# A change to a kernel

A Trainium2 kernel in Tile. Each change is traced through the code before it is run; then its result is given, and at the end why.

## The inputs

From the reference program:

~~~python
D_MODEL = 1024
BATCH = 1
SEQ = 2048
DEPTH = 1
N_MIXERS = 2
EPS = 1e-6
GLA_HEADS = 4
GLA_DK = D_MODEL // 2 // GLA_HEADS
GLA_DV = D_MODEL // GLA_HEADS
GLA_GATE_RANK = 16
GLA_GATE_TAU = 16.0
GLA_CHUNK = 64
GLA_IN = 2 * GLA_HEADS * GLA_DK + GLA_HEADS * GLA_DV + GLA_GATE_RANK + GLA_HEADS * GLA_DV
MLA_HEADS = 8
MLA_NOPE = 128
MLA_ROPE = 64
MLA_V = D_MODEL // MLA_HEADS
MLA_Q_LORA = D_MODEL // 4
MLA_KV_LORA = D_MODEL // 8
MLA_IN = MLA_Q_LORA + MLA_KV_LORA + MLA_ROPE
MLA_SCALE = (MLA_NOPE + MLA_ROPE) ** -0.5
ROPE_THETA = 10000.0
Q_BLOCK = 128
MOE_GROUPS = 8
MOE_PER_GROUP = 8
MOE_EXPERTS = MOE_GROUPS * MOE_PER_GROUP
MOE_TOPK = 2
MOE_FF = D_MODEL // 4
MOE_BLOCK = 128
kernel_name = 'hybrid_gla_mla_hier_moe'
_drawn_inputs = setup_inputs
def setup_inputs(seed: int = 0) -> dict:
    key = jax.random.key(seed)
    ks = jax.random.split(key, 24)
    f32 = jnp.float32
    n_gla = (DEPTH + N_MIXERS - 1) // N_MIXERS
    n_mla = DEPTH // N_MIXERS
    def nrm(k, shape, fan_in):
        return jax.random.normal(k, shape, f32) * (fan_in ** -0.5)
    def gain(k, shape):
        return 1.0 + 0.1 * jax.random.normal(k, shape, f32)
    x = jax.random.normal(ks[0], (BATCH, SEQ, D_MODEL), f32)
    offsets = jax.random.randint(ks[1], (BATCH, 1), 0, 4096, dtype=jnp.int32)
    positions = offsets + jnp.arange(SEQ, dtype=jnp.int32)[None, :]
    return {
        'x': x,
        'positions': positions,
        'attn_norm': gain(ks[2], (DEPTH, D_MODEL)),
        'ffn_norm': gain(ks[3], (DEPTH, D_MODEL)),
        'final_norm': gain(ks[4], (D_MODEL,)),
        'gla_w_in': nrm(ks[5], (n_gla, D_MODEL, GLA_IN), D_MODEL),
        'gla_w_gate': nrm(ks[6], (n_gla, GLA_GATE_RANK, GLA_HEADS * GLA_DK), GLA_GATE_RANK),
        'gla_b_gate': 0.1 * jax.random.normal(ks[7], (n_gla, GLA_HEADS * GLA_DK), f32),
        'gla_out_norm': gain(ks[8], (n_gla, GLA_DV)),
        'gla_w_o': nrm(ks[9], (n_gla, GLA_HEADS * GLA_DV, D_MODEL), GLA_HEADS * GLA_DV),
        'mla_w_in': nrm(ks[10], (n_mla, D_MODEL, MLA_IN), D_MODEL),
        'mla_q_norm': gain(ks[11], (n_mla, MLA_Q_LORA)),
        'mla_w_uq': nrm(ks[12], (n_mla, MLA_Q_LORA, MLA_HEADS, MLA_NOPE + MLA_ROPE), MLA_Q_LORA),
        'mla_kv_norm': gain(ks[13], (n_mla, MLA_KV_LORA)),
        'mla_w_uk': nrm(ks[14], (n_mla, MLA_KV_LORA, MLA_HEADS, MLA_NOPE), MLA_KV_LORA),
        'mla_w_uv': nrm(ks[15], (n_mla, MLA_KV_LORA, MLA_HEADS, MLA_V), MLA_KV_LORA),
        'mla_w_o': nrm(ks[16], (n_mla, MLA_HEADS * MLA_V, D_MODEL), MLA_HEADS * MLA_V),
        'moe_w_group': nrm(ks[17], (DEPTH, D_MODEL, MOE_GROUPS), D_MODEL),
        'moe_w_expert': nrm(ks[18], (DEPTH, D_MODEL, MOE_EXPERTS), D_MODEL),
        'moe_w1': nrm(ks[19], (DEPTH, MOE_EXPERTS, D_MODEL, MOE_FF), D_MODEL),
        'moe_w3': nrm(ks[20], (DEPTH, MOE_EXPERTS, D_MODEL, MOE_FF), D_MODEL),
        'moe_w2': nrm(ks[21], (DEPTH, MOE_EXPERTS, MOE_FF, D_MODEL), MOE_FF),
    }
def setup_inputs(seed=0):
    import zlib
    import numpy as np
    out = dict(_drawn_inputs(seed))
    spreads = {}
    factors = {}
    for name, (base, spread) in spreads.items():
        noise = np.random.default_rng([zlib.crc32(name.encode()), seed]).standard_normal(out[name].shape)
        drawn = base * np.exp(spread * noise) if base else spread * noise
        out[name] = __import__('jax').numpy.asarray(drawn.astype(out[name].dtype))
    for name, factor in factors.items():
        out[name] = (out[name] * factor).astype(out[name].dtype)
    return out
~~~

## The kernel

This version passes the check below. Parts that the changes do not touch are left out, as marked.

~~~python
from collections import deque
from contextlib import ExitStack
import numpy as np
import concourse.bass as bass
import concourse.tile as tile
from concourse import mybir
from concourse._compat import with_exitstack
from concourse.masks import make_identity
F32 = mybir.dt.float32
F32R = mybir.dt.float32r
BF16 = mybir.dt.bfloat16
I32 = mybir.dt.int32
U32 = mybir.dt.uint32
AF = mybir.ActivationFunctionType
OP = mybir.AluOpType
PSUM = bass.MemoryType.PSUM
DRAM = bass.MemoryType.DRAM
S = 2048
D = 1024
NT = S // 128
NK = D // 128
H = 4
DK = 128
DV = 256
RANK = 16
TAU = 16.0
EPS = 1e-6
CH = 64
MID = 32
BLK = 512
NB = S // BLK
E = 64
FF = 256
GR = 8
# ... lines 35 to 41 stand in the diff
XBS = 3
YS = 3
MERGE = 3
CAP = 96
ROWS = CAP // 16
MORE = 128
SLOTS = CAP + MORE * ((S + 12 - CAP + MORE - 1) // MORE)
NSENT = 4 * S
ORDER = [i % GR * (E // GR) + i // GR for i in range(E)]
NTAIL = 29
LN_EXP = "natural_log_exp_and_others"
def split(nc, hi, lo, src, scale=None, eng=None):
    eng = eng or nc.vector
    if scale is None:
        nc.scalar.activation(hi, src, AF.Copy)
        eng.tensor_tensor(lo, src, hi.bitcast(F32), op=OP.subtract)
    else:
        nc.scalar.activation(hi, src, AF.Copy, scale=scale)
        eng.scalar_tensor_tensor(lo, src, scale, hi.bitcast(F32), op0=OP.mult, op1=OP.subtract)
def mm3(nc, out, x, w, start, stop):
# ... lines 62 to 71 stand in the diff
    nc.vector.tensor_tensor(t, y, y, op=OP.mult)
    nc.vector.tensor_tensor(t, t, v, op=OP.mult)
    nc.vector.tensor_scalar(t, t, -0.5, 1.5, op0=OP.mult, op1=OP.add)
    nc.vector.tensor_tensor(y, y, t, op=OP.mult)
    return y
def big_tile(big, dtype=F32R):
    return big.tile([128, D], dtype, name="big")
class Slots:
    def __init__(self):
        self.pools, self.owner = [], {}
    def add(self, pool, n):
        self.pools.append([pool, n])
    def tile(self, dtype=F32R):
        for p in self.pools:
            if p[1]:
                p[1] -= 1
                t = big_tile(p[0], dtype)
                self.owner[id(t)] = (p, t)
                return t
        raise AssertionError("no slot is free")
    def free(self, *tiles):
        for t in tiles:
            self.owner.pop(id(t))[0][1] += 1
    def room(self):
        return sum(p[1] for p in self.pools)
def phase_gla(tc, c, a, s, big, ep):
    nc = tc.nc
    with ExitStack() as ctx:
        one = ctx.enter_context(tc.tile_pool(name="g_one", bufs=1, side="right", reuse_waits="tile"))
        wk = ctx.enter_context(tc.tile_pool(name="g_wk", bufs=1, side="right", reuse_waits="tile"))
        vp = ctx.enter_context(tc.tile_pool(name="g_vp", bufs=6, side="right", reuse_waits="tile"))
        sm = ctx.enter_context(tc.tile_pool(name="g_sm", bufs=2, side="right", reuse_waits="tile"))
        ps = ctx.enter_context(tc.tile_pool(name="g_ps", bufs=1, space=PSUM, reuse_waits="tile"))
        ident = c["ident"]
        warm = ps.tile([128, BLK], F32, name="misc", bufs=2)
        for _ in range(11):
            nc.tensor.matmul(warm[:, 0:128], c["ones"], c["ones"], start=True, stop=True)
        g_attn = one.tile([128, NK], F32, name="g_attn")
        nc.scalar.dma_start(g_attn, a["attn_norm"].rearrange("(k p) -> p k", p=128), allow_slow_non_contiguous=True)
        WQ, WV, HT, halves = {}, {}, {}, {}
        def raw_wqk(h, j):
            r = big_tile(big, F32)
            nc.sync.dma_start(r, a["w_qk"][h, :, j * D:(j + 1) * D])
            return r
        def raw_wvr(h, j):
            r = big_tile(big, F32)
            nc.sync.dma_start(r, a["w_vr"][h, :, j * D:(j + 1) * D])
            return r
        def split_w(raw, first, width, store, h, parts=None, eng=None):
            if (h, first, width) not in halves:
                halves[h, first, width] = big_tile(big), big_tile(big)
            hi, lo = halves[h, first, width]
            for i in parts or range(D // width):
                sl = slice(i * width, (i + 1) * width)
                split(nc, hi[:, sl], lo[:, sl], raw[:, sl], g_attn[:, first + i:first + i + 1], eng)
                store[h, first + i] = (hi[:, sl], lo[:, sl])
        def raw_x(b, j):
            r = big_tile(big, F32)
            nc.sync.dma_start(r, a["xT"][b, :, j * D:(j + 1) * D])
            return r
        def split_x(b, j, raw, eng=None):
            hi, lo = big_tile(big), big_tile(big)
            split(nc, hi, lo, raw, eng=eng)
            HT[0, b, j] = (hi, lo)
        def store_x(b, j):
            hi, lo = HT[0, b, j]
            nc.sync.dma_start(s["hT"][b, j, 0], hi.bitcast(F32))
            nc.sync.dma_start(s["hT"][b, j, 1], lo.bitcast(F32))
        def load_x(h, b, j):
            hi, lo = big_tile(big), big_tile(big)
            nc.sync.dma_start(hi.bitcast(F32), s["hT"][b, j, 0])
            nc.sync.dma_start(lo.bitcast(F32), s["hT"][b, j, 1])
            HT[h, b, j] = (hi, lo)
        rx = {}
        def pieces(src, n):
            r = big_tile(big, F32)
            w = D // n
            return r, [lambda i=i: nc.sync.dma_start(r[:, i * w:(i + 1) * w], src[:, i * w:(i + 1) * w]) for i in range(n)]
        def split_half(b, j, raw, i):
            if i == 0:
                HT[0, b, j] = big_tile(big), big_tile(big)
            hi, lo = HT[0, b, j]
            sl = slice(i * BLK, (i + 1) * BLK)
            split(nc, hi[:, sl], lo[:, sl], raw[:, sl])
        for j in range(2):
            rw, lw = pieces(a["w_qk"][0, :, j * D:(j + 1) * D], 2)
            x0, l0 = pieces(a["xT"][0, :, 2 * j * D:(2 * j + 1) * D], 2)
            x1, l1 = pieces(a["xT"][0, :, (2 * j + 1) * D:(2 * j + 2) * D], 2)
            for f in (lw[0], l0[0], l0[1], lw[1], l1[0], l1[1]):
                f()
            for i, (xr, xj) in enumerate(((x0, 2 * j), (x1, 2 * j + 1))):
# ... lines 163 to 170 left out
        wg_raw, wa_raw = setup[:, 0:H * DK], setup[:, H * DK:H * DK + NK * RANK].rearrange("p (k r) -> p k r", r=RANK)
# ... lines 172 to 175 left out
        bias = big_tile(big, F32)
        nc.gpsimd.dma_start(bias[0:1, 0:H * DK], a["b_gate"])
# ... lines 178 to 180 left out
        wa = one.tile([128, NK, NA], F32R, name="wa")
# ... lines 182 to 193 left out
        def late_setup():
            nc.vector.tensor_tensor(wa_raw, wa_raw, g_attn[:, :, None].to_broadcast([128, NK, RANK]), op=OP.mult)
            split(nc, wa[:, :, 0:RANK], wa[:, :, 32:32 + RANK], wa_raw)
            for i in (64, 96):
                nc.scalar.activation(wa[:, :, i:i + RANK], wa_raw, AF.Copy)
            nc.scalar.activation(wg, wg_raw, AF.Copy)
            nc.vector.tensor_tensor(wg[96:NA], wg_raw[96:NA], wg[96:NA].bitcast(F32), op=OP.subtract)
            both = [bias[0:1, i * H * DK:(i + 1) * H * DK] for i in range(2)]
            hi = both[1].bitcast(F32R)
            nc.scalar.activation(hi, both[0], AF.Copy)
            nc.gpsimd.dma_start(wg[NA:NA + 1, :].bitcast(F32), both[1])
            nc.vector.tensor_tensor(both[0].bitcast(F32R), both[0], both[1], op=OP.subtract)
            nc.gpsimd.dma_start(wg[NA + 1:NA + 2, :].bitcast(F32), both[0])
# ... lines 207 to 212 left out
        rs2 = one.tile([128, NT], F32, name="rs2")
        rsh = one.tile([128, NT], F32, name="rsh")
        DG = {}
        XS = {}
        def load_stats(b, t):
            XS[b, t] = sm.tile([128, D], F32, name="xs") if b else big_tile(big, F32)
            nc.sync.dma_start(XS[b, t], a["x"][b * BLK + t * 128:b * BLK + (t + 1) * 128, :])
        def square(b, t):
            if t == 0:
                XS[b] = sm.tile([128, 4], F32, name="xssq")
            if b == 0 and t > 1:
                nc.vector.scalar_tensor_tensor(XS[b, t], XS[b, t], 1.0, XS[b, t], op0=OP.mult, op1=OP.mult,
                                               accum_out=XS[b][:, t:t + 1])
            else:
                nc.scalar.activation(XS[b, t], XS[b, t], AF.Square, accum_out=XS[b][:, t:t + 1])
        def stats(b):
            ssq = XS[b]
            ln_exp()
            r = rsqrt_mean(nc, sm, ssq, D, 4, "xr")
            sl = slice(4 * b, 4 * b + 4)
# ... lines 233 to 241 left out
        def proj_a_mm(b):
            dg = DG[b]
            p = ps.tile([128, BLK], F32, name="misc", bufs=2)
            for k in range(NK):
                hi, lo = xk(0, b, k)
                nc.tensor.matmul(p[0:NA, :], wa[:, k, :], hi, start=(k == 0), stop=False)
                nc.tensor.matmul(p[0:NA, :], wa[:, k, :], lo, start=False, stop=(k == NK - 1))
            bc = ps.tile([128, BLK], F32, name="misc", bufs=2)
# ... lines 250 to 252 left out
        def proj_a_out(b):
            p, bc = PA[b]
            blk = slice(b * BLK, (b + 1) * BLK)
            r = DG[b].rearrange("p t i -> p (t i)")
            nc.scalar.activation(r, bc, AF.Copy)
            nc.vector.tensor_tensor(p[0:NA, :], p[0:NA, :], r[0:NA], op=OP.mult)
            nc.scalar.activation(aT[0:NA, blk], p[0:NA, :], AF.Copy)
            lo = slice(64, 64 + RANK)
            nc.vector.tensor_tensor(aT[lo, blk], p[lo, :], aT[lo, blk].bitcast(F32), op=OP.subtract)
        def xk(h, b, k):
            hi, lo = HT[h, b, k // 2]
            sl = slice(k % 2 * BLK, (k % 2 + 1) * BLK)
            return hi[:, sl], lo[:, sl]
        Q, K, V, GT, G = {}, {}, {}, {}, {}
        def proj_qk(n, which, k0=0, k1=NK):
            h, b = divmod(n, NB)
            if k0 == 0:
                for w in which:
                    (Q, K)[w][n] = ps.tile([128, BLK], F32, name="pq" if w == 0 else "pk")
            for k in range(k0, k1):
                for w in which:
                    o = slice(w * DK, (w + 1) * DK)
                    hi, lo = WQ[h, k]
                    mm3(nc, (Q, K)[w][n], (hi[:, o], lo[:, o]), xk(h, b, k), k == 0, k == NK - 1)
        PV = {}
        def proj_vr(n, t, k0=0, k1=NK, tag="pvr"):
            h, b = divmod(n, NB)
            if k0 == 0:
                PV[n, t] = ps.tile([128, 512], F32, name=tag, bufs=2)
            sl = slice(t * 128, (t + 1) * 128)
            for k in range(k0, k1):
                hi, lo = xk(h, b, k)
                mm3(nc, PV[n, t], (hi[:, sl], lo[:, sl]), WV[h, k], k == 0, k == NK - 1)
        def proj_vr_out(n, t):
            h, b = divmod(n, NB)
            p = PV[n, t]
            col = slice(4 * b + t, 4 * b + t + 1)
# ... lines 290 to 293 left out
            nc.scalar.activation(g, p[:, DV:], AF.Tanh, scale=rsh[:, col])
            table[0] = None
            nc.vector.scalar_tensor_tensor(g, g, 1.0, p[:, DV:], op0=OP.add, op1=OP.mult)
# ... lines 297 to 299 left out
        def gates(n):
            h, b = divmod(n, NB)
            z = ps.tile([128, BLK], F32, name="misc", bufs=2)
# ... lines 303 to 306 left out
            nc.scalar.activation(t, t, AF.Exp, scale=-1.0)
            nc.scalar.activation(t, t, AF.Ln, bias=1.0)
            nc.vector.scalar_tensor_tensor(t, z, 0.0, t, op0=OP.min, op1=OP.subtract)
            g = wk.tile([128, BLK], F32, name="gt_g")
            nc.vector.tensor_tensor_scan(g, reset, t, 0.0, OP.mult, OP.add)
            G[n] = (t, g)
        def decays(n):
# ... lines 314 to 320 left out
            dec = sm.tile([128, NC], F32, name="dec")
            dec2 = sm.tile([128, NP], F32, name="dec2")
            nc.scalar.activation(eI, g, AF.Exp, scale=1.0 / TAU)
            nc.scalar.activation(dec, gc[:, :, CH - 1], AF.Exp, scale=1.0 / TAU)
            nc.vector.tensor_tensor(t3, gc, gc[:, :, MID:MID + 1].to_broadcast([128, NC, CH]), op=OP.subtract)
            nc.scalar.activation(qA, t, AF.Exp, scale=1.0 / TAU)
            nc.scalar.activation(kA, t, AF.Exp, scale=-1.0 / TAU)
            nc.vector.tensor_tensor(t3, gc[:, :, CH - 1:CH].to_broadcast([128, NC, CH]), gc, op=OP.subtract)
            nc.scalar.activation(eS, t, AF.Exp, scale=1.0 / TAU)
# ... lines 330 to 332 left out
        def products(n):
# ... lines 334 to 341 left out
            for half, x in ((0, 0), (1, 2)):
                nc.vector.scalar_tensor_tensor(qX[:, :, x, :], q4[:, :, half, :], sc, eI4[:, :, half, :],
                                               op0=OP.mult, op1=OP.mult)
            nc.vector.tensor_tensor(qX[:, :, 1, :], qX[:, :, 2, :], decp[:, :, 0:1].to_broadcast([128, NP, CH]), op=OP.mult)
            for half, x in ((0, 2), (1, 1)):
                nc.vector.tensor_tensor(kX[:, :, x, :], k4[:, :, half, :], eS4[:, :, half, :], op=OP.mult)
# ... lines 348 to 351 left out
        KS, AT, ST, OG, SSQ = {}, {}, {}, {}, {}
        def chunk1(n, p):
            qA, kA, qX, kX, qI, dec2 = G[n]
            m = ps.tile([128, BLK], F32, name="misc", bufs=2)
            sl = slice(p * 128, (p + 1) * 128)
# ... lines 357 to 359 left out
            ks = sm.tile([128, 2, 128], F32R, name="ks")
# ... lines 361 to 364 left out
            at = sm.tile([128, 2, 128], F32R, name="at")
            split(nc, at[:, 0, :], at[:, 1, :], f)
            AT[n, p] = at
        def chunk2(n, p):
# ... lines 369 to 371 left out
            at, ks, v = AT[n, p], KS[n, p], V[n, p]
            v2 = (v[:, 0, :], v[:, 1, :])
            pd = ps.tile([128, DV], F32, name="pd")
            mm3(nc, pd, (ks[:, 0, :], ks[:, 1, :]), v2, True, True)
            po = ps.tile([128, DV], F32, name="po")
            mm3(nc, po, (at[:, 0, :], at[:, 1, :]), v2, True, first)
# ... lines 378 to 416 left out
        def init_table():
# ... lines 418 to 421 left out
            left, at = SLOTS * E // 128, 0
            while left:
                n = min(left, D // 2)
                nc.sync.dma_start(s["table"][at:at + 128 * n].rearrange("(p n) w -> p n w", p=128), v[:, 0:n, :])
                left, at = left - n, at + 128 * n
# ... lines 427 to 623 left out
        for n in range(4, N):
# ... lines 625 to 630 left out
            if not nxt:
                ep.raw_wo(range(0, 4))
                ep.load_o(0)
                ep.load_o(1)
# ... lines 635 to 654 left out
            if not nxt:
                ep.split_wo(range(0, 2), pool)
# ... lines 657 to 674 left out
            if not nxt:
                ep.split_wo(range(2, 4), pool)
# ... lines 677 to 692 left out
        ep.raw_wo(range(4, NK))
        ep.load_x(0)
        ep.load_x(1)
        pm = {0: [ps.tile([128, 512], F32, name=t) for t in ("pq", "pk")],
              1: [ps.tile([128, 512], F32, name="pvr", bufs=2) for _ in range(2)]}
        ep.mm(pm[0], 0, 0, 2)
        step()
        ep.split_wo(range(4, 6), pool)
        ep.mm(pm[0], 0, 2, 4)
        epi_b(N - 2)
        ep.mm(pm[1], 1, 0, 2)
        step()
        ep.split_wo(range(6, 7), pool)
        ep.split_wo(range(7, 8))
        ep.mm(pm[1], 1, 2, 4)
# ... lines 708 to 710 left out
        ep.mm(pm[0], 0, 4, NK)
        ep.add(pm[0], 0)
        epi_b(N - 1)
        ep.mm(pm[1], 1, 4, NK)
        ep.add(pm[1], 1)
class OutProj:
    def __init__(self, tc, a, s, slots):
        self.nc, self.a, self.s, self.slots = tc.nc, a, s, slots
        self.raw, self.w, self.o, self.x1 = {}, {}, {}, {}
    def raw_wo(self, ks):
        for k in ks:
            self.raw[k] = self.slots.tile(F32)
            self.nc.sync.dma_start(self.raw[k], self.a["w_o"][k * 128:(k + 1) * 128, :])
    def split_wo(self, ks, eng=None):
        for k in ks:
            self.w[k] = self.slots.tile(), self.slots.tile()
            split(self.nc, *self.w[k], self.raw[k], eng=eng)
            self.slots.free(self.raw[k])
    def load_o(self, t):
        self.o[t] = self.slots.tile(), self.slots.tile()
        for i, x in enumerate(self.o[t]):
            self.nc.sync.dma_start(x.bitcast(F32), self.s["oT"][t, i])
# ... lines 733 to 753 stand in the diff
    nc = tc.nc
    with ExitStack() as ctx:
        sm = ctx.enter_context(tc.tile_pool(name="r_sm", bufs=2, side="right", reuse_waits="tile"))
        ps = ctx.enter_context(tc.tile_pool(name="r_ps", bufs=1, space=PSUM, reuse_waits="tile"))
        ident = c["ident"]
        wr = one.tile([128, NK, GR + E], F32, name="wr")
        nc.scalar.dma_start(wr, a["w_router"].rearrange("(k p) r -> p k r", p=128))
        gcol = one.tile([128, NK], F32, name="gcol")
        nc.scalar.dma_start(gcol, a["ffn_norm"].rearrange("(k p) -> p k", p=128), allow_slow_non_contiguous=True)
        gff = slots.tile(F32)
        nc.sync.dma_start(gff, bass.AP(tensor=a["ffn_norm"].tensor, offset=a["ffn_norm"].offset, ap=[[0, 128], [1, D]]))
        iota = one.tile([128, 128], F32, name="iota")
        nc.gpsimd.iota(iota, pattern=[[1, 128]], base=0, channel_multiplier=0, allow_small_or_imprecise_dtypes=True)
        slot = one.tile([128, CAP], F32, name="slot")
# ... lines 768 to 771 left out
        before = one.tile([128, 128], BF16, name="before")
        nc.gpsimd.tensor_scalar(before, diff, 0.0, None, op0=OP.is_gt)
        ones = one.tile([128, 128], BF16, name="onesb")
        nc.gpsimd.memset(ones, 1.0)
        seen = one.tile([128, E], BF16, name="seen")
        nc.gpsimd.memset(seen, 0.0)
        first = one.tile([1, E], F32, name="first")
        nc.gpsimd.iota(first.rearrange("p (a b c) -> p a b c", a=GR // 4, b=4), pattern=[[0, GR // 4], [4, 4], [0, E // GR]], base=0,
                       channel_multiplier=0, allow_small_or_imprecise_dtypes=True)
        nc.gpsimd.tensor_copy(seen[0:1, :], first)
        ent = one.tile([128, NT, 2, 2], I32, name="ent")
        nc.gpsimd.iota(ent[:, :, :, 0], pattern=[[128, NT], [0, 2]], base=0, channel_multiplier=1)
        spacer = one.tile([1, 1], F32, name="spacer")
# ... lines 785 to 794 stand in the diff
        def stat(t):
# ... lines 796 to 802 stand in the diff
            add(t)
            stat(t)
            store(t)
        def norm(t):
            h, r = X[t]
# ... lines 808 to 828 stand in the diff
            mx = sm.tile([128, 2, 8], F32, name="mx")
            gi = sm.tile([128, 8], U32, name="gi")
            nc.vector.max(mx[:, 0, :], lg[:, 0:GR])
            nc.vector.max_index(gi, mx[:, 0, :], lg[:, 0:GR])
            gif = sm.tile([128, 1], F32, name="gif")
            nc.vector.tensor_copy(gif, gi[:, 0:1])
            pen = sm.tile([128, GR], F32, name="pen")
            nc.vector.tensor_scalar(pen, iota[:, :GR], gif, None, op0=OP.is_equal)
            nc.vector.tensor_scalar(pen, pen, 2 * BIG, -BIG, op0=OP.mult, op1=OP.add)
            le = sm.tile([128, E], F32, name="le")
            nc.vector.tensor_tensor(le.rearrange("p (g e) -> p g e", g=GR),
                                    lg[:, GR:].rearrange("p (g e) -> p g e", g=GR),
# ... lines 841 to 848 stand in the diff
            oh = sm.tile([128, 2, E], BF16, name="oh")
            for i in range(2):
# ... lines 851 to 864 stand in the diff
            nc.vector.tensor_scalar(p[:, 0:2], ex[:, 1, 0:2], rc[:, 1:2], None, op0=OP.mult)
            nc.vector.tensor_tensor(p[:, 2:3], p[:, 0:1], p[:, 1:2], op=OP.add)
            nc.vector.reciprocal(rc[:, 2:3], p[:, 2:3])
            nc.vector.tensor_scalar(ent[:, t, :, 1].bitcast(F32), p[:, 0:2], rc[:, 2:3], rc[:, 0:1], op0=OP.mult, op1=OP.mult)
        def place(t):
            address(t, rank(t))
            put(t)
        def rank(t):
            m, oh = R[t][:2]
            pr = ps.tile([128, 2 * E], F32, name="prk")[:, 0:E]
            nc.tensor.matmul(pr, before, m, start=True, stop=False)
            nc.tensor.matmul(pr, ones, seen, start=False, stop=True)
            pos = sm.tile([128, 2], F32, name="pos")
            pj = sm.tile([128, E], F32, name="pj")
            for i in range(2):
                nc.vector.scalar_tensor_tensor(pj, pr, 1.0, oh[:, i, :], op0=OP.mult, op1=OP.mult,
                                               accum_out=pos[:, i:i + 1])
            return pos
        ADDR = {}
        def address(t, pos):
            m, ef = R[t][0], R[t][2]
            ADDR[t] = one.tile([128, 2], I32, name=f"addr{t}") if t >= NT - MERGE else sm.tile([128, 2], I32, name="addr")
            nc.vector.scalar_tensor_tensor(ADDR[t], pos, float(E), ef, op0=OP.mult, op1=OP.add)
            nc.vector.tensor_tensor(seen, seen, m, op=OP.add)
        def put(t):
            addr = ADDR[t]
            for i in range(2):
                nc.gpsimd.memset(spacer, 0.0)
                st = nc.gpsimd.indirect_dma_start(
                    out=s["table"], out_offset=bass.IndirectOffsetOnAxis(ap=addr[:, i:i + 1], axis=0),
                    in_=ent[:, t, i, :], in_offset=None)
                for o in scat:
                    tc.declare_no_dep(st.ins, o.ins, reason="every slot is written once")
                scat.append(st)
        MG = {}
        def part(t, pos):
            oh = R[t][1]
            both = slots.tile(F32)
# ... lines 903 to 922 stand in the diff
        nc.gpsimd.iota(gone, pattern=[[128, MERGE]], base=S - 128 * MERGE - NSENT, channel_multiplier=1, allow_small_or_imprecise_dtypes=True)
        for t in (2, 3):
            ep.load_o(t)
            ep.load_x(t)
        L = NT - 1
        early = one.tile([CAP, E, 2], I32, name="early")
        nc.vector.tensor_tensor(wr, wr, gcol[:, :, None].to_broadcast([128, NK, GR + E]), op=OP.mult)
        for t in range(2):
            finish(t)
            norm(t)
        for t in range(2, L):
            tr = {2: (0,), 3: (1,)}.get(t, (t - 2, t - 1) if t == 4 else (t - 1,))
            out_proj(t, 0, 4)
            transpose(tr[0])
            out_proj(t, 4, 6)
            if len(tr) > 1:
                transpose(tr[1])
            out_proj(t, 6, NK)
            for x in tr:
                logits(x)
            if t + 2 < NT:
                ep.load_o(t + 2)
                ep.load_x(t + 2)
            for x in {2: (), 3: (0,), 4: (1,), 5: (2, 3)}.get(t, (t - 2,)):
                place(x)
            finish(t)
            if t >= 5:
                ex.fetch(min(t - 4, WIDE[0]))
            for x in tr:
                choose(x)
# ... lines 953 to 995 stand in the diff
            for t in range(NT - MERGE, NT):
                put(t)
        return rest
class Experts:
    def __init__(self, tc, a):
        self.nc, self.a = tc.nc, a
        self.slots, self.n = deque(), 0
        self.raw, self.w = {}, {}
        order = []
        for e in range(E + 1):
            order += [(e, 0), (e, 1), (e - 1, 2)]
        self.order = [x for x in order if 0 <= x[0] < E]
        self.fetched = self.done = 0
    def add(self, pool, n):
        self.slots.extend([pool] * n)
        self.n += n
    def tile(self, dtype):
        p = self.slots.popleft()
        return p.tile([128, W2], dtype, name="wide"), p
# ... lines 1015 to 1020 left out
    def split(self, e, j, late=None):
        r, p = self.raw.pop((e, j))
        (hi, ph), (lo, pl) = self.tile(F32R), self.tile(F32R)
        self.nc.scalar.activation(hi, r, AF.Copy)
# ... lines 1025 to 1029 left out
        self.w[e, j] = hi, lo, (ph, pl)
# ... lines 1031 to 1034 left out
def phase_moe(tc, c, a, s, ex, plan, rest):
    nc = tc.nc
    with ExitStack() as ctx:
        wk = ctx.enter_context(tc.tile_pool(name="m_wk", bufs=2, side="right", reuse_waits="tile"))
        ps = ctx.enter_context(tc.tile_pool(name="m_ps", bufs=1, space=PSUM, reuse_waits="tile"))
        left = ctx.enter_context(tc.tile_pool(name="wide_l", bufs=WIDE[1], side="left", reuse_waits="tile"))
        xp = ctx.enter_context(tc.tile_pool(name="m_x", bufs=1, side="left", reuse_waits="tile"))
        ex.add(left, WIDE[1])
        ident = c["ident"]
        tok = s["tok"]
        xbs = [xp.tile([128, D], F32, name=f"xb{i}") for i in range(XBS)]
        spacer = wk.tile([1, 2], F32, name="spacer2", bufs=1)
        scat = []
        XT, HID, UP, HT, PD, Y = {}, {}, {}, {}, {}, {}
        def gather(e):
            if e >= E:
                return
            if e < XBS:
                nc.gpsimd.memset(xbs[e][0:CAP, :], 0.0)
            nc.gpsimd.indirect_dma_start(
                out=xbs[e % XBS][0:CAP, :], out_offset=None, in_=s["h"],
                in_offset=bass.IndirectOffsetOnAxis(ap=tok[:, ORDER[e]:ORDER[e] + 1], axis=0),
                bounds_check=S - 1, oob_is_err=False)
        def xtrans(e):
            if e >= E:
                return
            p = ps.tile([128, NK, 128], F32, name="ptr")
            x = xbs[e % XBS]
            for k in range(NK):
                nc.tensor.transpose(p[:, k, 0:CAP], x[0:CAP, k * 128:(k + 1) * 128], ident[0:CAP, 0:CAP])
            hi, lo = (xp.tile([128, NK, CAP], F32R, name=n, bufs=2) for n in ("xhi", "xlo"))
            split(nc, hi, lo, p[:, :, 0:CAP])
            XT[e] = hi, lo
        def up(e, j):
            if j == 0:
                UP[e] = ps.tile([128, 512], F32, name="pu", bufs=2)
            hi, lo = XT[e]
            whi, wlo = ex.use(e, j)
            for i in range(4):
                k = 4 * j + i
                ws = slice(i * 512, (i + 1) * 512)
                mm3(nc, UP[e][0:CAP, :], (hi[:, k, :], lo[:, k, :]), (whi[:, ws], wlo[:, ws]), k == 0, k == NK - 1)
        def act(e):
            g = wk.tile([128, FF], F32, name="sg", bufs=1)
            nc.scalar.activation(g[0:CAP], UP[e][0:CAP, 0:FF], AF.Silu)
            HID[e] = wk.tile([128, FF], F32, name="hid")
            nc.vector.tensor_tensor(HID[e][0:CAP], g[0:CAP], UP[e][0:CAP, FF:], op=OP.mult)
        def htrans(e):
            p = ps.tile([128, 2, 128], F32, name="pht")
            for k in range(2):
                nc.tensor.transpose(p[:, k, 0:CAP], HID[e][0:CAP, k * 128:(k + 1) * 128], ident[0:CAP, 0:CAP])
            ht = wk.tile([128, 2, 2, 128], F32R, name="ht", bufs=1)
            split(nc, ht[:, 0, :, 0:CAP], ht[:, 1, :, 0:CAP], p[:, :, 0:CAP])
            HT[e] = ht
        def down_mm(e):
            PD[e] = ps.tile([128, D], F32, name="pd")
            ht, (whi, wlo) = HT[e], ex.use(e, 2)
            for k in range(2):
                for i in range(2):
                    ws = slice(k * D + i * 512, k * D + (i + 1) * 512)
                    mm3(nc, PD[e][0:CAP, i * 512:(i + 1) * 512], (ht[:, 0, k, 0:CAP], ht[:, 1, k, 0:CAP]),
                        (whi[:, ws], wlo[:, ws]), k == 0, k == 1)
        def down(e):
            Y[e] = xp.tile([128, D], F32, name="y", bufs=YS)
            nc.scalar.activation(Y[e][0:CAP, :], PD[e][0:CAP, :], AF.Copy, scale=s["gate"][:, ORDER[e]:ORDER[e] + 1])
        def scatter(e):
            st = nc.gpsimd.indirect_dma_start(
                out=s["X"], out_offset=bass.IndirectOffsetOnAxis(ap=tok[:, ORDER[e]:ORDER[e] + 1], axis=0),
                in_=Y[e][0:CAP, :], in_offset=None, bounds_check=S - 1, oob_is_err=False, compute_op=OP.add)
            for i, o in enumerate(scat):
                if i % GR != e % GR:
# ... lines 1106 to 1110 left out
        warm = ps.tile([128, 512], F32, name="pu", bufs=2)
        ex.fetch(ex.n - 4)
        for e in range(2):
            gather(e)
        ex.split(0, 0, after_gathers)
        for _ in range(WARM):
            nc.tensor.matmul(warm[:, 0:128], ident, ident, start=True, stop=True)
        ex.split(0, 1)
# ... lines 1119 to 1122 left out
        for e in range(E + 1):
# ... lines 1124 to 1133 left out
            if e + 1 < E:
                ex.split(e + 1, 0)
                ex.fetch(ex.n - PAIRS)
# ... lines 1137 to 1139 left out
            if e + 1 < E:
                ex.split(e + 1, 1)
                ex.fetch(ex.n - PAIRS)
            if live:
                ex.split(e, 2)
                ex.fetch(ex.n - PAIRS)
# ... lines 1146 to 1151 left out
def plan_more(tc, s, one):
    nc = tc.nc
    ci = one.tile([128, E], I32, name="ci")
    nc.vector.tensor_scalar(ci, s["counts"], float(MORE - 1 - CAP), None, op0=OP.add)
# ... lines 1156 to 1158 left out
    on = one.tile([128, E], F32, name="on")
    nc.vector.memset(on, 1.0)
    end = one.tile([128, E], F32, name="end")
    nc.vector.tensor_tensor_scan(end, on, more, 0.0, OP.mult, OP.add)
# ... lines 1163 to 1168 left out
    nc.vector.scalar_tensor_tensor(junk, past, 1.0, on, op0=OP.mult, op1=OP.mult, accum_out=acc[:, 0:1])
    nc.vector.scalar_tensor_tensor(junk, past, 1.0, more, op0=OP.mult, op1=OP.mult, accum_out=acc[:, 1:2])
    todo = one.tile([128, 2], I32, name="todo")
    nc.vector.tensor_scalar(todo[:, 0:1], acc[:, 0:1], float(E - 1), None, op0=OP.min)
    nc.vector.tensor_scalar(todo[:, 1:2], acc[:, 1:2], -1.0, row, op0=OP.mult, op1=OP.add)
# ... lines 1174 to 1180 left out
def phase_more(tc, c, a, s, slots):
    nc = tc.nc
    with ExitStack() as ctx:
        ps = ctx.enter_context(tc.tile_pool(name="o_ps", bufs=1, space=PSUM, reuse_waits="tile"))
# ... lines 1185 to 1191 left out
        with tc.For_i(0, n, 1) as i:
            SP = [mybir.EngineType.SP]
            e = nc.values_load(tl[0:1, bass.ds(i * 2, 1)], engines=SP, min_val=0, max_val=E - 1)
            b = nc.values_load(tl[0:1, bass.ds(i * 2 + 1, 1)], engines=SP, min_val=0, max_val=(SLOTS - CAP) // MORE - 1)
            for k in range(6):
                nc.sync.dma_start(w[k], a["w_moe"][bass.ds(e, 1), k // 2, :, k % 2 * D:(k % 2 + 1) * D].rearrange("o p f -> p (o f)"))
            nc.sync.dma_start(tab, s["table"][CAP * E:].rearrange("(b p e) w -> b p e w", p=MORE, e=E)[
# ... lines 1199 to 1202 left out
            for j in range(2):
                p = ps.tile([128, 512], F32, name="p", bufs=2)
                for k in range(4):
                    nc.tensor.transpose(p[:, k * 128:(k + 1) * 128], x[:, (4 * j + k) * 128:(4 * j + k + 1) * 128], ident)
                nc.scalar.activation(xt[:, j * 512:(j + 1) * 512], p, AF.Copy)
            pu = ps.tile([128, 512], F32, name="pu")
            for k in range(NK):
                nc.tensor.matmul(pu, xt[:, k * 128:(k + 1) * 128], w[k // 2][:, k % 2 * 512:(k % 2 + 1) * 512],
                                 start=(k == 0), stop=(k == NK - 1))
            nc.scalar.activation(hid, pu[:, 0:FF], AF.Silu)
            nc.vector.tensor_tensor(hid, hid, pu[:, FF:], op=OP.mult)
            p = ps.tile([128, 256], F32, name="pt")
            for k in range(2):
                nc.tensor.transpose(p[:, k * 128:(k + 1) * 128], hid[:, k * 128:(k + 1) * 128], ident)
            nc.scalar.activation(ht, p, AF.Copy)
            for j in range(2):
                p = ps.tile([128, 512], F32, name="p", bufs=2)
# ... lines 1220 to 1222 left out
                nc.scalar.activation(y[:, j * 512:(j + 1) * 512], p, AF.Copy, scale=tab[:, 1:2].bitcast(F32))
            nc.gpsimd.indirect_dma_start(
                out=s["X"], out_offset=bass.IndirectOffsetOnAxis(ap=tab[:, 0:1], axis=0),
                in_=y, in_offset=None, bounds_check=S - 1, oob_is_err=False, compute_op=OP.add)
        slots.free(*w, *own)
def phase_tail(tc, c, a, s, slots, gf):
    nc = tc.nc
    GRP = 4
    with ExitStack() as ctx:
        sm = ctx.enter_context(tc.tile_pool(name="t_sm", bufs=2, side="right", reuse_waits="tile"))
        junk = [slots.tile(F32) for _ in range(2)]
        X, SS, R = {}, {}, {}
        def load(t):
            X[t] = slots.tile(F32)
            nc.sync.dma_start(X[t], s["X"][t * 128:(t + 1) * 128, :])
        def square(t):
            if t % GRP == 0:
                SS[t // GRP] = sm.tile([128, GRP], F32, name="ssq")
            nc.scalar.activation(junk[t % 2], X[t], AF.Square, accum_out=SS[t // GRP][:, t % GRP:t % GRP + 1])
        def root(g):
            v = sm.tile([128, GRP], F32, name="v")
            nc.vector.tensor_scalar(v, SS[g], 1.0 / D, EPS, op0=OP.mult, op1=OP.add)
            y = sm.tile([128, GRP], F32, name="r")
            nc.scalar.activation(y, v, AF.Ln)
            nc.scalar.activation(y, y, AF.Exp, scale=-0.5)
            R[g] = v, y
        def refine(g):
            v, y = R[g]
            u = sm.tile([128, GRP], F32, name="u")
            nc.vector.tensor_tensor(u, y, y, op=OP.mult)
            nc.vector.tensor_tensor(u, u, v, op=OP.mult)
            nc.vector.tensor_scalar(u, u, -0.5, 1.5, op0=OP.mult, op1=OP.add)
            nc.vector.tensor_tensor(y, y, u, op=OP.mult)
        def norm(t):
            g, i = divmod(t, GRP)
            nc.vector.scalar_tensor_tensor(X[t], X[t], R[g][1][:, i:i + 1], gf, op0=OP.mult, op1=OP.mult)
            nc.sync.dma_start(a["out"][t * 128:(t + 1) * 128, :], X[t])
        NG = NT // GRP
        for t in range(NT):
# ... lines 1262 to 1269 left out
        for g in range(NG):
            if g + 1 < NG:
                root(g + 1)
                for t in range((g + 2) * GRP, min((g + 3) * GRP, NT)):
# ... lines 1274 to 1279 left out
def trunk(ctx, tc, a):
    nc = tc.nc
    dram = ctx.enter_context(tc.tile_pool(name="dram", bufs=1, space=DRAM))
    s = {
        "hT": dram.tile([NB, NK // 2, 2, 128, D], F32, name="s_hT"),
        "oT": dram.tile([NT, 2, 128, D], F32, name="s_oT"),
        "h": dram.tile([S, D], F32, name="s_h"),
        "table": dram.tile([SLOTS * E, 2], I32, name="s_table"),
        "todo": dram.tile([128, 2], I32, name="s_todo"),
        "X": dram.tile([S, D], F32, name="s_X"),
    }
    consts = ctx.enter_context(tc.tile_pool(name="consts", bufs=1))
# ... lines 1292 to 1298 left out
    with ExitStack() as main:
        big = main.enter_context(tc.tile_pool(name="bigs", bufs=NBIG, side="left"))
        slots = Slots()
        slots.add(big, NBIG)
        ep = OutProj(tc, a, s, slots)
        phase_gla(tc, c, a, s, big, ep)
        plan = ctx.enter_context(tc.tile_pool(name="plan", bufs=1, side="right", reuse_waits="tile"))
        one = ctx.enter_context(tc.tile_pool(name="r_one", bufs=1, side="right", reuse_waits="tile"))
        right = ctx.enter_context(tc.tile_pool(name="wide_r", bufs=WIDE[0], side="right", reuse_waits="tile"))
        ex = Experts(tc, a)
# ... lines 1309 to 1311 left out
    with ExitStack() as main:
        big = main.enter_context(tc.tile_pool(name="tails", bufs=NTAIL, side="left", reuse_waits="tile"))
        slots = Slots()
# ... lines 1315 to 1352 left out
~~~

## The check

Each version is built for the chip and then run in the instruction-level simulator with its race detector on. The run must end, and the outputs must be finite and agree with the reference within bounds. A version can fail by a data race, a semaphore race, a deadlock, NaN or inf, wrong values, a read of memory that it has not written, or a refusal by the build. The simulator fills memory that was never written with NaN and refuses most reads of bytes that still belong to an earlier tile. Tile gives a tile its slot at its first write; tiles of one tag take their slots in the order in which the code first writes them, while other ready work may be reordered; a deadlock over slots is found when the kernel is built.

## Change 1, to the kernel above

~~~diff
--- before.py
+++ after.py
@@ -35,7 +35,7 @@
 BIG = 1.0e30
 NBIG = 30
 NA = 96 + RANK
-WARM = 14
+WARM = 28
 W2 = 2 * D
 WIDE = (9, 10)
 PAIRS = 8
@@ -62,10 +62,10 @@
     nc.tensor.matmul(out, x[0], w[0], start=start, stop=False)
     nc.tensor.matmul(out, x[0], w[1], start=False, stop=False)
     nc.tensor.matmul(out, x[1], w[0], start=False, stop=stop)
-def rsqrt_mean(nc, pool, ssq, n, width, tag):
+def rsqrt_mean(nc, pool, ssq, n, width, tag, bufs=2):
     v = pool.tile([128, width], F32, name=tag + "v")
     nc.vector.tensor_scalar(v, ssq, 1.0 / n, EPS, op0=OP.mult, op1=OP.add)
-    y = pool.tile([128, width], F32, name=tag + "y")
+    y = pool.tile([128, width], F32, name=tag + "y", bufs=bufs)
     nc.scalar.activation(y, v, AF.Ln)
     nc.scalar.activation(y, y, AF.Exp, scale=-0.5)
     t = pool.tile([128, width], F32, name=tag + "t")
@@ -733,21 +733,21 @@
     def load_x(self, t):
         self.x1[t] = self.slots.tile(F32)
         self.nc.sync.dma_start(self.x1[t], self.a["x"][t * 128:(t + 1) * 128, :])
-    def mm(self, pm, t, k0, k1):
+    def mm(self, pm, t, k0, k1, halves=(0, 1)):
         hi, lo = self.o[t]
         for k in range(k0, k1):
             sl = slice(k * 128, (k + 1) * 128)
             whi, wlo = self.w[k]
             for xo, w in ((hi, whi), (hi, wlo), (lo, whi)):
-                for i in range(2):
+                for i in halves:
                     self.nc.tensor.matmul(pm[i], xo[:, sl], w[:, i * 512:(i + 1) * 512],
                                           start=(k == 0 and w is whi and xo is hi), stop=(k == NK - 1 and xo is lo))
-            if t == NT - 1:
+            if t == NT - 1 and 1 in halves:
                 self.slots.free(whi, wlo)
-        if k1 == NK:
+        if k1 == NK and 1 in halves:
             self.slots.free(hi, lo)
-    def add(self, pm, t):
-        for i in range(2):
+    def add(self, pm, t, halves=(0, 1)):
+        for i in halves:
             sl = slice(i * 512, (i + 1) * 512)
             self.nc.vector.tensor_tensor(self.x1[t][:, sl], pm[i], self.x1[t][:, sl], op=OP.add)
 def phase_out(tc, c, a, s, slots, ep, ex, one):
@@ -785,10 +785,10 @@
         scat = []
         nc.scalar.preload_act_table_set(LN_EXP)
         PM, X, LG, HT, R = {}, {}, {}, {}, {}
-        def out_proj(t, k0, k1):
-            if k0 == 0:
+        def out_proj(t, k0, k1, halves=(0, 1)):
+            if t not in PM:
                 PM[t] = [ps.tile([128, 512], F32, name=f"pm{i}", bufs=2) for i in range(2)]
-            ep.mm(PM[t], t, k0, k1)
+            ep.mm(PM[t], t, k0, k1, halves)
         def add(t):
             if t in PM:
                 ep.add(PM[t], t)
@@ -796,7 +796,7 @@
             h = slots.tile(F32)
             ssq = sm.tile([128, 1], F32, name="ssq")
             nc.scalar.activation(h, ep.x1[t], AF.Square, accum_out=ssq)
-            X[t] = (h, rsqrt_mean(nc, sm, ssq, D, 1, "r"))
+            X[t] = (h, rsqrt_mean(nc, sm, ssq, D, 1, "r", 4))
         def store(t):
             nc.sync.dma_start(s["X"][t * 128:(t + 1) * 128, :], ep.x1[t])
         def finish(t):
@@ -808,21 +808,20 @@
             nc.vector.scalar_tensor_tensor(h, ep.x1[t], r, gff, op0=OP.mult, op1=OP.mult)
             nc.sync.dma_start(s["h"][t * 128:(t + 1) * 128, :], h)
             slots.free(h, ep.x1[t])
-        def transpose(t):
-            hT = slots.tile(F32)
-            for i in range(2):
+        def transpose(t, halves=(0, 1)):
+            hT = HT[t] = HT[t] if t in HT else slots.tile(F32)
+            for i in halves:
                 p = ps.tile([128, 512], F32, name="ptr", bufs=2)
                 for k in range(4):
                     kk = 4 * i + k
                     nc.tensor.transpose(p[:, k * 128:(k + 1) * 128], ep.x1[t][:, kk * 128:(kk + 1) * 128], ident)
                 nc.scalar.activation(hT[:, i * 512:(i + 1) * 512], p, AF.Copy)
-            HT[t] = hT
         def logits(t):
             pl = ps.tile([128, 2 * E], F32, name="pl")[:, 0:GR + E]
             for k in range(NK):
                 nc.tensor.matmul(pl, HT[t][:, k * 128:(k + 1) * 128], wr[:, k, :], start=(k == 0), stop=(k == NK - 1))
             LG[t] = sm.tile([128, GR + E], F32, name="lg")
-            nc.vector.tensor_scalar(LG[t], pl, X[t][1], None, op0=OP.mult)
+            nc.vector.tensor_copy(LG[t], pl)
             slots.free(HT[t])
         def choose(t):
             lg = LG[t]
@@ -841,8 +840,6 @@
                                     pen[:, :, None].to_broadcast([128, GR, E // GR]), op=OP.min)
             ei = sm.tile([128, 8], U32, name="ei")
             nc.vector.max(mx[:, 1, :], le)
-            neg = sm.tile([128, 2], F32, name="neg")
-            nc.vector.tensor_scalar(neg, mx[:, :, 0], -1.0, None, op0=OP.mult)
             nc.vector.max_index(ei, mx[:, 1, :], le)
             ef = sm.tile([128, 2], F32, name="ef")
             nc.vector.tensor_copy(ef, ei[:, 0:2])
@@ -851,14 +848,15 @@
                 nc.vector.tensor_scalar(oh[:, i, :], iota[:, :E], ef[:, i:i + 1], None, op0=OP.is_equal)
             m = sm.tile([128, E], BF16, name="m")
             nc.vector.tensor_tensor(m, oh[:, 0, :], oh[:, 1, :], op=OP.add)
-            R[t] = (m, oh, ef, mx, neg)
+            R[t] = (m, oh, ef, mx)
         def weigh(t):
-            mx, neg = R[t][3:]
-            lg = LG[t]
+            mx, lg, r = R[t][3], LG[t], X[t][1]
+            neg = sm.tile([128, 2], F32, name="neg")
+            nc.vector.tensor_scalar(neg, mx[:, :, 0], r, -1.0, op0=OP.mult, op1=OP.mult)
             ex = sm.tile([128, 2, 8], F32, name="ex")
             sums = sm.tile([128, 2], F32, name="sums")
-            nc.scalar.activation(ex[:, 0, :], lg[:, 0:GR], AF.Exp, bias=neg[:, 0:1], accum_out=sums[:, 0:1])
-            nc.scalar.activation(ex[:, 1, :], mx[:, 1, :], AF.Exp, bias=neg[:, 1:2], accum_out=sums[:, 1:2])
+            nc.scalar.activation(ex[:, 0, :], lg[:, 0:GR], AF.Exp, bias=neg[:, 0:1], scale=r, accum_out=sums[:, 0:1])
+            nc.scalar.activation(ex[:, 1, :], mx[:, 1, :], AF.Exp, bias=neg[:, 1:2], scale=r, accum_out=sums[:, 1:2])
             rc = sm.tile([128, 3], F32, name="rc")
             nc.vector.reciprocal(rc[:, 0:2], sums)
             p = sm.tile([128, 3], F32, name="p")
@@ -903,20 +901,21 @@
             rhs = both[:, 0:4 * E].rearrange("p (i w e) -> p i w e", i=2, w=2)
             at = both[:, 4 * E:4 * E + 2 * CAP].rearrange("p (i c) -> p i c", i=2)
             for i in range(2):
+                nc.scalar.activation(rhs[:, i, 0, :], oh[:, i, :], AF.Copy, scale=gone[:, t - NT + MERGE:t - NT + MERGE + 1])
                 nc.vector.tensor_scalar(at[:, i, :], slot, pos[:, i:i + 1], None, op0=OP.is_equal)
-                for w, v in enumerate((gone[:, t - NT + MERGE:t - NT + MERGE + 1], ent[:, t, i, 1:2].bitcast(F32))):
-                    nc.scalar.activation(rhs[:, i, w, :], oh[:, i, :], AF.Copy, scale=v)
             MG[t] = both, at, rhs
-        def merge(p, ts):
+        def part_gate(t):
+            oh, rhs = R[t][1], MG[t][2]
+            for i in range(2):
+                nc.scalar.activation(rhs[:, i, 1, :], oh[:, i, :], AF.Copy, scale=ent[:, t, i, 1:2].bitcast(F32))
+        def merge(p, w, ts):
             for t in ts:
                 both, at, rhs = MG[t]
                 for i in range(2):
-                    nc.tensor.matmul(p[0:CAP], at[:, i, :], rhs[:, i].rearrange("p w e -> p (w e)"),
+                    nc.tensor.matmul(p[0:CAP, w * E:(w + 1) * E], at[:, i, :], rhs[:, i, w, :],
                                      start=(t == NT - MERGE and i == 0), stop=(t == NT - 1 and i == 1))
-                slots.free(both)
-        def merged(p, early):
-            nc.vector.tensor_tensor(s["tok"], p[0:CAP, 0:E], early[:, :, 0], op=OP.add)
-            nc.vector.tensor_tensor(s["gate"], p[0:CAP, E:], early[:, :, 1].bitcast(F32), op=OP.add)
+                if w:
+                    slots.free(both)
         s["tok"] = one.tile([CAP, E], I32, name="tok")
         s["gate"] = one.tile([CAP, E], F32, name="gate")
         gone = one.tile([128, MERGE], F32, name="gone")
@@ -953,43 +952,57 @@
                 weigh(x)
             if t < L - 1:
                 norm(t)
-        out_proj(L, 0, 4)
+        out_proj(L, 0, 4, (0,))
         transpose(L - 1)
         norm(L - 1)
-        out_proj(L, 4, 6)
-        pos = rank(L - 2)
-        part(L - 2, pos)
+        out_proj(L, 4, NK, (0,))
+        pos2 = rank(L - 2)
+        part(L - 2, pos2)
+        part_gate(L - 2)
         logits(L - 1)
+        ep.add(PM[L], L, (0,))
+        hs, ssq = slots.tile(F32), sm.tile([128, 2], F32, name="ssq2")
+        half = [slice(i * 512, (i + 1) * 512) for i in range(2)]
+        nc.scalar.activation(hs[:, half[0]], ep.x1[L][:, half[0]], AF.Square, accum_out=ssq[:, 0:1])
         choose(L - 1)
-        out_proj(L, 6, NK)
+        out_proj(L, 0, 4, (1,))
         for b in range(ROWS):
             nc.sync.dma_start(early[b:CAP:ROWS], s["table"].rearrange("(p e) w -> p e w", e=E)[16 * b:16 * (b + 1)])
-        add(L)
+        transpose(L, (0,))
         weigh(L - 1)
-        address(L - 2, pos)
-        transpose(L)
-        stat(L)
-        pos = rank(L - 1)
-        hs = slots.tile(F32)
-        nc.vector.tensor_tensor(hs, ep.x1[L], gff, op=OP.mult)
-        slots.free(gff, X[L][0])
-        part(L - 1, pos)
+        address(L - 2, pos2)
+        out_proj(L, 4, 6, (1,))
+        pos1 = rank(L - 1)
+        out_proj(L, 6, NK, (1,))
+        nc.vector.tensor_tensor(hs[:, half[0]], ep.x1[L][:, half[0]], gff[:, half[0]], op=OP.mult)
+        ep.add(PM[L], L, (1,))
+        nc.scalar.activation(hs[:, half[1]], ep.x1[L][:, half[1]], AF.Square, accum_out=ssq[:, 1:2])
+        transpose(L, (1,))
+        nc.vector.tensor_tensor(hs[:, half[1]], ep.x1[L][:, half[1]], gff[:, half[1]], op=OP.mult)
+        ssum = sm.tile([128, 1], F32, name="ssum")
+        nc.vector.tensor_tensor(ssum, ssq[:, 0:1], ssq[:, 1:2], op=OP.add)
+        part(L - 1, pos1)
+        part_gate(L - 1)
+        X[L] = (None, rsqrt_mean(nc, sm, ssum, D, 1, "r", 4))
         logits(L)
         nc.scalar.activation(hs, hs, AF.Copy, scale=X[L][1])
+        nc.gpsimd.dma_start(s["h"][L * 128:(L + 1) * 128, :], hs)
+        nc.gpsimd.dma_start(s["X"][L * 128:(L + 1) * 128, :], ep.x1[L])
+        address(L - 1, pos1)
         last = ps.tile([128, 2 * E], F32, name="pl")
-        address(L - 1, pos)
-        nc.sync.dma_start(s["h"][L * 128:(L + 1) * 128, :], hs)
-        store(L)
-        slots.free(hs, ep.x1[L])
+        merge(last, 0, range(NT - MERGE, L))
         choose(L)
+        pos = rank(L)
+        part(L, pos)
+        merge(last, 0, (L,))
+        nc.vector.tensor_tensor(s["tok"], last[0:CAP, 0:E], early[:, :, 0], op=OP.add)
+        slots.free(gff, hs, ep.x1[L])
         weigh(L)
-        pos = rank(L)
-        merge(last, range(NT - MERGE, L))
-        part(L, pos)
-        merge(last, (L,))
-        merged(last, early)
+        part_gate(L)
+        merge(last, 1, range(NT - MERGE, NT))
+        nc.vector.tensor_tensor(s["gate"], last[0:CAP, E:], early[:, :, 1].bitcast(F32), op=OP.add)
         address(L, pos)
-        pc = ps.tile([128, 2 * E], F32, name="pl")[:, 0:E]
+        pc = ps.tile([128, 2 * E], F32, name="prk")[:, 0:E]
         nc.tensor.matmul(pc, ones, seen, start=True, stop=True)
         nc.vector.tensor_copy(s["counts"], pc)
         def rest():
~~~

### Trace

1. Hunks in order.
 - `WARM` 14→28: count of warm matmuls into `pu`.
 - `rsqrt_mean`: `bufs` for tag `…y`, default 2.
 - `OutProj.mm`/`add`: `halves`, with slot frees only when half 1 runs.
 - `out_proj`: allocation by `t not in PM`, and `halves`.
 - `stat`: `ry` gets 4 buffers.
 - `transpose`: halves, one `HT[t]`.
 - `logits`: plain copy, no `r`.
 - `choose`/`weigh`: `neg` moves, and `r` becomes the activation scale.
 - `part` splits into `part` and `part_gate`; `merge` takes one 64-column side of `last`.
 - Tail for L=15: reordered, `hs` taken early, tags `ssq2` and `ssum` added, two stores on gpsimd, `pc` moved from `pl` to `prk`.

2. Do the unscaled logits change the routing? `pen` is ±1e30 and `le` is min(lg, pen), so it holds raw logits in the chosen group and -1e30 elsewhere. `r` is positive, so the indices from `max_index` keep their order. In `weigh`, `neg` = -r·mx and the activation computes exp(r·lg - r·mx), the old exponent up to rounding. The group has 8 experts, so `mx[:, 1, :]` holds exactly its logits. ScalarE computes func(scale·in + bias) with `[128,1]` pointers, and `r` and `neg` are both fp32. The new `tensor_scalar` takes a pointer and an immediate. The values stand.

3. Does `ry` live long enough? It now lasts from `stat(t)` to `weigh(t)`. Trip t=2: `finish(2)`, then `weigh(0)`; ry 0,1,2 are live. Trip 3: ry 1,2,3. Trip 4: `tr`=(2,3), `finish(4)` precedes `weigh(2)`, so 2,3,4 are live. Trip 5: 4,5. Tail: `weigh(14)` precedes the `rsqrt_mean` for 15. The maximum is 3 of 4 buffers. With the default of 2 this would have blocked; the argument 4 closes it. `lg` peaks at 2 (trip 4), and so does `mx`.

4. Half-split projection, t=15. `PM[15]` is made at `out_proj(L, 0, 4, (0,))`. Half 0 runs k=0..3, then 4..7; start is at k=0 hi/whi, stop at k=7 lo. Half 1 runs 0..3, 4..5, 6..7 in `pm1`, a separate 2 KiB bank. Each `w[k]` pair is freed once, under `1 in halves`, and `hi, lo` once at k1=8 with half 1. For the other t, `halves=(0,1)` keeps the old order and frees. t=0 and 1 never enter `PM` here, so `add` skips them as before.

5. Can `slots.tile` run out now that the weights stay longer? After the loop: 16 weight tiles, gff, o[15] 2, x1[15], x1[14], h[14] = 22. `HT[14]` makes 23, `norm(14)` gives 21, `part(13)` 22, `logits(14)` 21, `hs` 22, `HT[15]` 23. Then the weights come back. Below 30. At the end `both` is freed three times (w=1 over 13,14,15), along with gff, hs and x1[15]; `X[L]` holds None and is not freed. Balanced.

6. Half order of x1[15]. `ep.add(…, (0,))` writes columns 0:512 before Square on half 0 and before `transpose(L, (0,))`, which reads kk 0..3 only. `ep.add(…, (1,))` precedes Square on half 1, `transpose(L, (1,))` with kk 4..7, and the second product. `hs` half 0 is Square scratch first, then overwritten by x1·gff; half 1 likewise. Both halves are written before the scaling and the store. `ssum` adds two written columns. `HT[15]` has both halves before `logits(L)`.

7. Routing order. `rank(13)` follows `place(12)`. `address(13)` comes before `rank(14)`, `address(14)` before `rank(15)`, and `address(15)` before the `pc` matmul. So `seen` holds the right counts at each. `pos` has 2 buffers: pos2 ends at `address(13)` and pos1 at `address(14)`, both before the third. `oh`, `m`, `ef` of 13 are last read before `choose(15)`; those of 14 are read by `part`, `part_gate` and `address(14)`, also before it. No slot cycle.

8. `ent[:, t, i, 1]` is written at the end of `weigh(t)`. `part_gate(13)` follows `weigh(13)` of trip 14; `part_gate(14)` follows `weigh(14)`; `part_gate(15)` follows `weigh(15)`. `rhs` side 0 and `at` are written in `part`, side 1 in `part_gate`, and each merge reads only its own side. Columns 0:256 and 256:448 of `both` do not overlap.

9. The bank of `last`. Side 0 starts at t=13,i=0 and accumulates 13,14, then 15. Side 1 then starts in the same bank. The Trainium skill's PSUM page says `first_mm` clears written bits over the whole bank × quadrants, not data. A clear before side 0 ends would lose its sums. Can side 1 be scheduled earlier? Its bank is read by VectorE for `s["tok"]`, which needs side 0's last matmul; Tile serializes accesses of two engines to one bank of one tensor, so side 1's start waits for that read. Side 0's data is already out, and side 1's matmuls all write the same 64 columns, keeping their order. `s["gate"]` reads columns 64:128 afterwards. Neither a lost sum nor a PE/VectorE collision follows.

10. PSUM space: pm0 2, pm1 2, ptr 2, pl 1, prk 1 = 8 banks. `last` takes `pl` once the copy of `LG[15]` is done. `pc` takes `prk` after the `pos` reductions of `rank(15)`; both releases precede in the code, so moving `pc` off `pl` makes no cycle.

11. Stores on gpsimd: the same rows and bytes, fp32 to fp32. Could a later gather from `s["h"]`, or accumulate on `s["X"]`, pass them? The skill's DMA page says one queue does not order writes, so a completion wait is needed. `s["h"]` and `s["X"]` are Tile DRAM tiles, and the printed exemptions cover only scatter pairs, so the tracked write is waited for. The body of `after_gathers` is not printed. `early` still reads after the `put(12)` scatter and before the puts of `rest`.

12. Warm matmuls: 28 with `start=True` into one `pu` tile that nothing reads in the printed lines. Space: `ry` +2 and `ssq2`, `ssum` two each, under 1 KiB in all; the full total cannot be formed from the printed lines. The default `bufs=2` matches the `g_sm` pool.

13. Weighing: no printed line gives a certain fault. The riskiest new access is side 1's start in the bank of `last`, closed by the `s["tok"]` read placed between the two sides. What remains is unseen space and rounding of gate weights. The forecast is that the version will pass.

Verdict before the run: it passes the check (chance of passing: 86 in 100).

### Result

The version passed the check.

## Why change 1 passed

A near version deadlocked:

~~~text
DeadlockException: Deadlock detected!
Tile ry_7145 (needed by I-7146, InstActivation from kernel.py::69) is waiting for a slot of tag 'ry' (without tag= or offset=, a tile's tag is its name) of pool 'r_sm' (bufs=2); all of that tag's slots are held by ry_7031, ry_7047.
If the tiles on a line above must be live at the same time, raise bufs= for their tag or give some of them another tag.
  line 1362, in kernel: with tile.TileContext(nc) as tc:
~~~

From that version to this one:

~~~diff
--- before.py
+++ after.py
@@ -63,8 +63,8 @@
     nc.tensor.matmul(out, x[0], w[1], start=False, stop=False)
     nc.tensor.matmul(out, x[1], w[0], start=False, stop=stop)
-def rsqrt_mean(nc, pool, ssq, n, width, tag):
+def rsqrt_mean(nc, pool, ssq, n, width, tag, bufs=2):
     v = pool.tile([128, width], F32, name=tag + "v")
     nc.vector.tensor_scalar(v, ssq, 1.0 / n, EPS, op0=OP.mult, op1=OP.add)
-    y = pool.tile([128, width], F32, name=tag + "y")
+    y = pool.tile([128, width], F32, name=tag + "y", bufs=bufs)
     nc.scalar.activation(y, v, AF.Ln)
     nc.scalar.activation(y, y, AF.Exp, scale=-0.5)
@@ -797,5 +797,5 @@
             ssq = sm.tile([128, 1], F32, name="ssq")
             nc.scalar.activation(h, ep.x1[t], AF.Square, accum_out=ssq)
-            X[t] = (h, rsqrt_mean(nc, sm, ssq, D, 1, "r"))
+            X[t] = (h, rsqrt_mean(nc, sm, ssq, D, 1, "r", 4))
         def store(t):
             nc.sync.dma_start(s["X"][t * 128:(t + 1) * 128, :], ep.x1[t])
@@ -984,5 +984,5 @@
         part(L - 1, pos1)
         part_gate(L - 1)
-        X[L] = (None, rsqrt_mean(nc, sm, ssum, D, 1, "r"))
+        X[L] = (None, rsqrt_mean(nc, sm, ssum, D, 1, "r", 4))
         logits(L)
         nc.scalar.activation(hs, hs, AF.Copy, scale=X[L][1])
~~~

The weak point is how long `ry` lives. Before change 1, `logits(t)` applied the norm factor through `X[t][1]` before `finish(t + 2)` ran at the earliest. Two slots were therefore enough. Now `logits` only copies, and `weigh(t)` reads `r` in `neg` and as `scale=r`, after `finish` of the same trip.

By code order, in trip 2 `finish(2)` first writes a third `ry` while `weigh(0)` has yet to read that of 0 and `weigh(1)` that of 1. Trip 3 holds 1, 2, 3. Trip 4, where `tr` is (2, 3), holds 2, 3, 4. Trip 5 holds 4 and 5, and in the tail `weigh(L - 1)` precedes the last `rsqrt_mean`. The peak is three, and `bufs=4` covers it.

The near version had `bufs=2`. Its message names tag `ry` of pool `r_sm`, both slots held, and an InstActivation from the line that first writes `y`, the `AF.Ln` activation. The trip is not named; likely it is trip 2. The lines that differ are the `bufs` argument and its two callers.

The deciding rule comes from the message: tiles of one tag that must be live together need that many slots. The build found the deadlock, so no program reached a chip.

The trace in hindsight. Step 3 decided it: at most three `ry` live, four slots, and two "would have blocked". The near run confirms this.

Step 3 is false at "and so does `mx`". The loop runs `choose(x)` then `weigh(x)` for each `x`, and the tail ends `weigh(L - 1)` before `choose(L)`, so `mx` peaks at 1.

Step 5 is false at "`HT[15]` 23". `out_proj(L, 0, 4, (1,))` frees eight weight tiles before `transpose(L, (0,))`, so the count goes 22, 14, 15. The peak of 23 is at `HT[14]`, still below 30.

Steps 11 and 12 rested partly on left-out lines: `after_gathers`, the readers of `warm` and the space total. The pass settles the space and the tracked order for this build. Chip behaviour is not run.

To carry over. When a change moves the last read of a pool tile to a later call, count how many tiles of that tag are live at each first write, through the irregular trips and the tail, and compare that with `bufs`.
